# A change to a kernel

A Trainium2 kernel in raw Bass. Each change is traced through the code before it is run; then its result is given, and at the end why.

## The inputs

From the reference program:

~~~python
D_MODEL = 1024
BATCH = 1
SEQ = 256
DEPTH = 2
HEAD_DIM = 64
N_HEADS = D_MODEL // HEAD_DIM
SB_HEADS = N_HEADS // 4
DIL_HEADS = N_HEADS - SB_HEADS
DIL_PATTERNS = ((128, 1), (512, 4), (2048, 16))
DIL_GROUP_HEADS = DIL_HEADS // len(DIL_PATTERNS)
OUT_WIDTH = (SB_HEADS + DIL_GROUP_HEADS) * HEAD_DIM
BLOCK = 128
N_BUCKETS = 32
MAX_DISTANCE = 2048
D_FF = 2816
RWKV_HEAD = 64
RWKV_HEADS = D_MODEL // RWKV_HEAD
D_DECAY_LORA = 64
D_AAA_LORA = 64
D_GATE_LORA = 160
NORM_EPS = 1e-6
GN_EPS = 64e-5
NEG_INF = -1e30
N_EVEN = (DEPTH + 1) // 2
N_ODD = DEPTH // 2
D_PLE = 256
D_POOL = 512
D_CONV = D_MODEL - D_POOL
POOL_WINDOWS = (2, 4, 8, 16)
N_POOL_GROUPS = len(POOL_WINDOWS)
POOL_GROUP_DIM = D_POOL // N_POOL_GROUPS
CONV_WIDTH = 31
D_IN_PROJ = D_POOL + 2 * D_CONV
D_FF_DENSE = 2816
N_EXPERTS = 8
TOP_K = 2
D_FF_EXPERT = 3584
N_DENSE = (DEPTH + 1) // 2
N_MOE = DEPTH // 2
DEEPNORM_ALPHA = (2.0 * DEPTH) ** 0.25
DEEPNORM_BETA = (8.0 * DEPTH) ** -0.25
def setup_inputs(seed=0):
    out = dict(first_inputs(seed))
    for name, value in second_inputs(seed + 1).items():
        if name != "x":
            out[name + "_2"] = value
    return out
def setup_inputs(seed=0):
    import zlib
    import numpy as np
    out = dict(_drawn_inputs(seed))
    spreads = {}
    factors = {'attn_q_norm': 7.901,
     'attn_k_norm': 7.716,
     'rw_w1': 8.0,
     'rw_w2': 8.0,
     'rw_a2': 2.903,
     'rw_kk': 80.579,
     'rw_lnx_b': 8.0,
     'pool_scale_2': 23.347,
     'conv_b_2': 6.582,
     'conv_ln_g_2': 27.573,
     'conv_ln_b_2': 29.994}
    for name, (base, spread) in spreads.items():
        noise = np.random.default_rng([zlib.crc32(name.encode()), seed]).standard_normal(out[name].shape)
        drawn = base * np.exp(spread * noise) if base else spread * noise
        out[name] = __import__('jax').numpy.asarray(drawn.astype(out[name].dtype))
    for name, factor in factors.items():
        out[name] = (out[name] * factor).astype(out[name].dtype)
    return out
~~~

## The kernel

This version passes the check below. Parts that the changes do not touch are left out, as marked.

~~~python
from contextlib import ExitStack
import numpy as np
import concourse.bass as bass
from concourse import mybir
F32 = mybir.dt.float32
F32R = mybir.dt.float32r
ALU = mybir.AluOpType
ACT = mybir.ActivationFunctionType
AX_X = mybir.AxisListType.X
P = 128
D = 1024
T = 256
KT = D // P
# ... lines 14 to 72 left out
        at = CONST_AT[name]
# ... lines 74 to 86 left out
    before = (row < col).astype(np.float32)
# ... lines 88 to 163 left out
    def step(self, name):
        self.count += 1
        if self.counted:
            assert self.value[name] == self.count, (name, self.value[name], self.count)
        else:
            assert name not in self.value, name
            self.value[name] = self.count
        return self.semaphore, 1
    def at(self, name):
        return self.semaphore, self.value[name] if self.counted else 1
    def recount(self):
        self.count, self.counted = 0, True
class Uncounted:
    def silent(self, *args, **kwargs):
        return self
    matmul = transpose = activation = copy = mul = tensor_tensor = tensor_scalar = tensor_tensor_scan = silent
# ... lines 180 to 185 left out
        self.hidden = track(f"{name}_hidden_done")
        self.down = track(f"{name}_down_done")
class Kernel:
    def __init__(self, nc, ctx, dram, out):
# ... lines 190 to 205 left out
        source, scratch = sb_rounded("source", 2 * KT * T)
        self.source = source[:, 0:KT * T], source[:, KT * T:2 * KT * T]
        self.source_scratch = scratch[:, 0:KT * T], scratch[:, KT * T:2 * KT * T]
        self.source_pairs = source
        hidden_hi, self.hidden_scratch = sb_rounded("hidden_hi", 4 * T)
        self.hidden = hidden_hi, sb("hidden_lo", 4 * T, F32R)
        self.x = sb("x_T", KT * T)
        at = nc.sbuf_base
        self.xn = sb("normed_T", KT * T)
        other_hi = nc.alloc_sbuf_tensor_at("other_source_hi", [P, KT * T], F32R, offset=at)
        at = nc.sbuf_base
# ... lines 217 to 229 left out
        self.bank = [ctx.enter_context(nc.psum_tensor(f"bank{i}", [P, 512], F32)) for i in range(8)]
# ... lines 231 to 244 left out
        self.src_hi, self.src = track("source_hi_ready"), track("source_ready")
# ... lines 246 to 249 left out
        self.at_mm, self.at_act = track("attn_products_done"), track("attn_scalar_done")
# ... lines 251 to 272 left out
        self.unit = {(name, i): n for n, (name, i, _) in enumerate(stream)}
# ... lines 274 to 284 left out
        self.slot, self.landing, self.before = [], [], []
# ... lines 286 to 309 left out
        at = CONST_AT[name]
# ... lines 311 to 313 left out
    def raw_unit(self, name, i, rows=P, cols=UNIT):
        return self.raw_slots[self.slot[self.unit[name, i]]][0:rows, 0:cols]
    def weights(self, j):
        at = slice((j % HALVES) * HALF, (j % HALVES + 1) * HALF)
# ... lines 318 to 320 left out
def blk(tile, k, w=T):
    return tile[:, k * w:(k + 1) * w]
# ... lines 323 to 325 left out
def ahead(k, name, i, part, done, most=HALVES):
    n = k.unit[name, i]
    if part is None:
        before = [j for j, (m, _) in enumerate(k.halves) if m < n]
# ... lines 330 to 335 left out
def split_hi(k, name, i, part=None, most=HALVES):
    for j in ahead(k, name, i, part, k.hi_done, most):
# ... lines 338 to 343 left out
        k.act.copy(k.weights(j)[0], raw_half(k, j)).then_inc(k.w_hi_ready, 1)
        k.hi_done = j + 1
def split_lo(k, name, i, part=None, most=HALVES):
    for j in ahead(k, name, i, part, k.lo_done, most):
        hi, lo = k.weights(j)
        k.dve.wait_ge(k.w_hi_ready, j + 1)
        k.dve.tensor_tensor(lo, raw_half(k, j), hi.bitcast(F32), ALU.subtract).then_inc(k.w_ready, 1)
# ... lines 351 to 356 left out
def mm3(k, dst, w, at, src, src_at, start, stop, shared, moving_weights=False):
    for i, (a, b) in enumerate(((0, 0), (0, 1), (1, 0))):
        lhsT, rhs = (src[b][:, src_at], w[a][:, at]) if moving_weights else (w[a][:, at], src[b][:, src_at])
        ins = mm(k, dst, lhsT, rhs, start and i == 0, stop and i == 2, shared)
    return ins
def source_hi(k, fill, i, piece, width=T, src_hi=None):
    src_hi = src_hi or k.src_hi
    k.act.copy(blk(k.source[0], i, width), piece).then_inc(*src_hi.step((fill, i)))
def source_lo(k, fill, i, piece, width=T, src_hi=None, src=None):
    src_hi, src = src_hi or k.src_hi, src or k.src
    k.dve.wait_ge(*src_hi.at((fill, i)))
    k.dve.tensor_tensor(blk(k.source[1], i, width), piece, blk(k.source[0], i, width).bitcast(F32),
                        ALU.subtract).then_inc(*src.step((fill, i)))
# ... lines 370 to 399 left out
def centre_vector(k, f, z, n_k):
    k.dve.wait_ge(*k.norm_roots.at((f, "mean")))
    for i in range(n_k):
        k.dve.tensor_tensor(blk(z, i), blk(z, i), k.mean[:, :], ALU.subtract).then_inc(*k.normed.step((f, "centred", i)))
# ... lines 404 to 421 left out
    at = ROWS_AT[f]
    return k.arena[:, at:at + D], k.arena[:, at + D:at + 2 * D]
def norm_rows_load(k, f):
    at, (name, layer) = ROWS_AT[f], f
# ... lines 426 to 437 left out
def token_norm_vector(k, f, z, centred, ready, by_halves=False):
# ... lines 439 to 446 left out
    def scale(q):
        tt, c = divmod(q, 2)
        k.dve.wait_ge(*k.normed.at((f, "moments", tt)))
        k.dve.scalar_tensor_tensor(quarter(centred, q), z(q), n.mean[tt], quarter(gain, c), ALU.subtract, ALU.mult)\
# ... lines 451 to 509 left out
def turned_low_vector(k, fill, f, banks, bias, high, low, kt):
    k.dve.wait_ge(*k.src_hi.at((fill, kt | 1)))
    k.dve.scalar_tensor_tensor(low(kt), turned(k, banks, kt), k.col(bias, f[1] * KT + kt), high(kt).bitcast(F32),
                               ALU.add, ALU.subtract).then_inc(*k.src.step((fill, kt)))
# ... lines 514 to 524 left out
def split_x_scalar(k, fill, x_ready, f, src_hi=None):
    for i in range(KT):
        k.act.wait_ge(*x_ready.at((f, i)))
        source_hi(k, fill, i, blk(k.x, i), src_hi=src_hi)
def split_x_vector(k, fill, src_hi=None, src=None, residual=None):
    for i in range(KT):
        if residual is not None and i % (KT // 2) == 0:
            residual(range(i, i + KT // 2))
        source_lo(k, fill, i, blk(k.x, i), src_hi=src_hi, src=src)
def both_parts(k, bank, w, j, tiles, ready):
    for kt, at in tiles:
# ... lines 536 to 538 left out
    for kt, at in tiles:
# ... lines 540 to 543 left out
def ffn_tensor(k, f, tr, names, first, n, late=False):
    gate_name, up_name, down_name = names
    for i in range(n):
        banks = unit_banks(k, i)
        for part, name in ((0, gate_name), (1, up_name)):
            for s in range(2):
                j = k.half[name, first + i, s]
                k.pe.wait_ge(k.w_hi_ready, j + 1)
                for b in range(2):
# ... lines 553 to 556 left out
                    tiles = [(s * KT // 2 + k4, slice(k4 * CHUNK + b * P, k4 * CHUNK + (b + 1) * P)) for k4 in range(KT // 2)]
                    awaited = i == 0 and part == 0 and b == 0
                    ins = both_parts(k, banks[b][part], k.weights(j), j, tiles,
                                     lambda kt: k.pe.wait_ge(*k.src.at((f, kt))) if awaited else None)
# ... lines 561 to 578 left out
def down_tokens_tensor(k, f, tr, name, first, i, n, with_x=False):
    for b in range(2):
# ... lines 581 to 588 left out
        for q in range(4):
            tt, c = divmod(q, 2)
            at = (2 * (i % 2) + b) * T + tt * P
            ins = mm3(k, k.bank[q][:, :], k.weights(j), slice(c * WIDE, (c + 1) * WIDE), k.hidden, slice(at, at + P),
                      i == 0 and b == 0 and not with_x, False, True, True)
        ins.then_inc(k.w_read, 1)
def last_down_tokens_tensor(k, f, tr, name, u, i):
# ... lines 596 to 598 left out
    for q in range(4):
        tt, c = divmod(q, 2)
        for b in range(2):
            at = (2 * (i % 2) + b) * T + tt * P
            ins = mm3(k, k.bank[q][:, :], k.weights(halves[b]), slice(c * WIDE, (c + 1) * WIDE), k.hidden, slice(at, at + P),
                      False, b == 1, True, True)
        ins.then_inc(*tr.down.step((f, q)))
def down_tensor(k, f, tr, name, first, i, n):
    for b in range(2):
# ... lines 608 to 612 left out
        for c in range(KT):
            at = (2 * (i % 2) + b) * T
            ins = mm3(k, k.bank[c // 2][:, (c % 2) * T:(c % 2 + 1) * T], k.weights(j), slice(c * P, (c + 1) * P),
                      k.hidden, slice(at, at + T), i == 0 and b == 0 and c % 2 == 0, i == n - 1 and b == 1, True)
# ... lines 617 to 619 left out
def ffn_scalar(k, f, tr, names, first, n, late=False):
# ... lines 621 to 626 left out
    def low(i, b, tile, part):
        bank = unit_banks(k, i)[b][part]
        k.act.copy(blk(tile, 2 * (i % 2) + b), bank[:, T:2 * T]).then_inc(*tr.gates.step((f, i, b, ("gate", "up")[part])))
    for i in range(n):
# ... lines 631 to 645 left out
        for b in range(2):
# ... lines 647 to 650 left out
            k.act.copy(blk(k.hidden[0], j), blk(k.act_buf, j)).then_inc(*tr.gates.step((f, i, b, "hi")))
# ... lines 652 to 658 left out
def ffn_vector(k, f, tr, names, first, n, late=False):
# ... lines 660 to 669 left out
    for i in range(n):
# ... lines 671 to 693 left out
        for b in range(2):
            j = 2 * (i % 2) + b
            k.dve.wait_ge(*tr.gates.at((f, i, b, "hi")))
            k.dve.tensor_tensor(blk(k.hidden[1], j), blk(k.act_buf, j), blk(k.hidden[0], j).bitcast(F32), ALU.subtract)\
# ... lines 698 to 723 left out
def half_ffn_scalar(k, which, before):
    f = f"half{which}"
    for i in range(KT):
# ... lines 727 to 735 left out
        k.act.activation(ffn_source(k, 0, i), blk(k.x, i), ACT.Copy,
                         scale=k.col("ffn_norm", which * KT + i)).then_inc(*k.src_hi.step((f, i)))
# ... lines 738 to 745 left out
def half_ffn_vector(k, which, residual=None):
    f = f"half{which}"
    for i in range(KT):
        if residual is not None and i in (0, KT // 2):
# ... lines 750 to 754 left out
        k.dve.wait_ge(*k.src_hi.at((f, i)))
        k.dve.scalar_tensor_tensor(ffn_source(k, 1, i), blk(k.x, i), k.col("ffn_norm", which * KT + i),
                                   ffn_source(k, 0, i).bitcast(F32), ALU.mult, ALU.subtract)\
            .then_inc(*k.src.step((f, i)))
# ... lines 759 to 769 left out
def project_tensor(k, name, i, bank, fill=None, tokens_first=False, between=None, blocks=1):
    for s in range(2):
        jh = k.half[name, i, s]
        k.pe.wait_ge(k.w_ready, jh + 1)
        for j in range(2):
            for k4 in range(KT // 2):
                kt = s * KT // 2 + k4
                if fill is not None and j == 0:
                    k.pe.wait_ge(*k.src.at((fill, kt // blocks)))
                at, src_at = slice(k4 * CHUNK + j * P, k4 * CHUNK + (j + 1) * P), slice(kt * T, (kt + 1) * T)
                if tokens_first:
                    at = slice(k4 * CHUNK, (k4 + 1) * CHUNK)
                    src_at = slice(kt * T + j * P, kt * T + (j + 1) * P)
                ins = mm3(k, k.bank[bank][:, j * T:(j + 1) * T], k.weights(jh), at, k.source, src_at,
# ... lines 784 to 787 left out
class AttentionTiles:
    def __init__(self, k):
        A = KT * T
        self.Q, self.K, self.V = k.arena[:, 0:A], k.arena[:, A:2 * A], k.arena[:, 2 * A:3 * A]
        at = 3 * A
# ... lines 793 to 798 left out
        self.merged = k.arena[:, at:at + 4 * T]
# ... lines 800 to 805 left out
    def unit(self, i):
        tile, block = (self.Q, 2 * (i - 2)) if i < 6 else (self.K, 2 * (i - 5))
        return tile[:, block * T:(block + 2) * T]
    def norm_tiles(self, i):
        return [self.work[:, (2 * (i - 3) + j) % 4 * 2 * T:((2 * (i - 3) + j) % 4 + 1) * 2 * T] for j in range(2)]
    def task(self, j, tt):
        return self.slot[2 * (j % 2) + 1 - tt]
NORM_AFTER = {5: (3, 4), 6: (5,), 7: (6,), 8: (7,), 9: (8,)}
BY_TOKENS = (2, 9, 10, 11)
# ... lines 815 to 821 stand in the diff
    return i - 4 if i < 6 else i - 2
def task_banks(k, j, tt):
    return [k.bank[b] for b in TASK_BANKS[j % 2, tt]]
def attention_tensor(k):
    a = AttentionTiles(k)
    for i in range(12):
        if i >= 4:
            n = unit_before(i)
            k.pe.wait_ge(*(k.at_dve if n < 2 else k.at_act).at(("unit", n)))
# ... lines 831 to 847 left out
            for h in range(SB_HEADS):
                stick_values_tensor(k, a, h)
        if i == 10:
            dilated_logits_tensor(k, a, 0)
    dilated_turn_tensor(k, a, 0)
    attention_out_tensor(k, 0, 0, range(0, 4))
    dilated_values_tensor(k, a, 0)
# ... lines 855 to 862 stand in the diff
    for tt in range(TT):
        k.pe.wait_ge(*k.at_act.at(("values", 2, tt)))
    for s in range(2):
        attention_out_tensor(k, 0, s, range(4, KT))
    dilated_values_tensor(k, a, 3)
    for s in range(2):
        attention_out_tensor(k, 1, s, range(KT))
# ... lines 870 to 880 stand in the diff
        ins.then_inc(k.w_read, 1)
def token_sums_tensor(k):
    bank = k.bank[SUMS_BANK]
    k.pe.wait_ge(*k.square_sum.at(("attn", 1)))
    mm(k, bank[:, 0:T], k.con("ones"), blk(k.sq, 0), True, True)
    for tt in range(TT):
        ins = mm(k, bank[:, T + tt:T + tt + 1], k.sq[:, tt * P:(tt + 1) * P], k.con("ones")[:, 0:1], True, True)
    ins.then_inc(*k.norm_sums.step(("attn", "square")))
def stick_scores_tensor(k, a, h):
    rows, block, bank = slice(HEAD * (h % 2), HEAD * (h % 2) + HEAD), h // 2, k.bank[h]
    k.pe.wait_ge(*k.at_dve.at(("unit", 1)))
# ... lines 892 to 897 left out
    bank, plus, between = k.bank[h], a.slot[h][:, N_LOGIT:2 * N_LOGIT], a.slot[h][:, 2 * N_LOGIT:3 * N_LOGIT]
# ... lines 899 to 904 left out
def stick_values_tensor(k, a, h):
    rows, bank, wt = slice(HEAD * (h % 2), HEAD * (h % 2) + HEAD), k.bank[h], a.slot[h][:, 3 * N_LOGIT:4 * N_LOGIT]
    k.pe.wait_ge(*k.at_act.at(("unit", 2)))
    k.pe.wait_ge(*k.at_dve.at(("weights", h)))
    mm(k, bank[rows, 0:T], a.V[:, h * HEAD:(h + 1) * HEAD], wt[:, 0:T], True, False, True)
    mm(k, bank[rows, P:T], a.V[:, D + h * HEAD:D + (h + 1) * HEAD], wt[:, T:N_LOGIT], False, True, True)\
        .then_inc(*k.at_mm.step(("stick_values", h)))
def dilated_logits_tensor(k, a, j):
    rows = slice(HEAD * (j % 2), HEAD * (j % 2) + HEAD)
    if j == 0:
        k.pe.wait_ge(*k.at_dve.at(("normed", 8)))
        k.pe.wait_ge(*k.at_act.at(("stick_values", SB_HEADS - 1)))
    for tt in (1, 0):
        n_keys = P * (tt + 1)
        per_bank = min(N_GROUPS, 512 // n_keys)
        if j >= 2:
            k.pe.wait_ge(*k.at_act.at(("values", j - 2, tt)))
# ... lines 922 to 937 left out
def dilated_values_tensor(k, a, j):
    rows = slice(HEAD * (j % 2), HEAD * (j % 2) + HEAD)
    for tt in (1, 0):
        n, pt = N_GROUPS * (tt + 1), a.task(j, tt)[:, N_GROUPS * T:2 * N_GROUPS * T]
        k.pe.wait_ge(*k.at_act.at(("turned", j, tt, (n - 1) // 4)))
        for p in range(n):
            g, s_tile = p // (tt + 1), p % (tt + 1)
            head = SB_HEADS + GROUP_HEADS * g + j
            ins = mm(k, task_banks(k, j, tt)[0][rows, 0:P],
# ... lines 947 to 952 stand in the diff
def attention_scalar(k):
    a = AttentionTiles(k)
    for i in range(KT):
        k.act.wait_ge(*k.x_added.at(("half0", i)))
        k.act.activation(blk(k.source[0], i), blk(k.x, i), ACT.Copy, scale=k.col("mix_norm", i))\
            .then_inc(*k.src_hi.step(("attn", i)))
    squares_scalar(k, "attn", k.x, KT, lambda i: None)
    k.act.mul(a.minus, k.con("ident"), -1.0).then_inc(*k.at_act.step("minus"))
    for i in range(12):
        split_hi(k, "attn_w_in", i, 0)
        if i == 3:
            for h in range(SB_HEADS):
                soft = a.slot[h][:, 0:N_LOGIT]
                k.act.wait_ge(*k.at_act.at(("exp", h)))
                k.act.activation(soft, soft, ACT.Ln, bias=k.con("one"), scale=1.0).then_inc(*k.at_act.step(("ln", h)))
# ... lines 968 to 974 left out
        bank = k.bank[unit_bank(i)]
        if i in BY_TOKENS:
# ... lines 977 to 983 left out
            ins.then_inc(*k.at_act.step(("unit", i)))
        elif i >= 2:
            k.act.wait_ge(*k.taken("attn_w_in", i))
            k.act.copy(a.unit(i), bank[:, :])
            if i >= 7:
                k.act.wait_ge(*k.at_mm.at(("head_sum", i - 4)))
            k.act.activation(head_square(k, i), bank[:, :], ACT.Square).then_inc(*k.at_act.step(("unit", i)))
        if i == 2:
            for h in range(SB_HEADS):
                soft = a.slot[h][:, 0:N_LOGIT]
                k.act.wait_ge(*k.at_mm.at(("stick", h)))
                k.act.activation(soft, k.bank[h][:, 0:N_LOGIT], ACT.Abs).then_inc(*k.at_act.step(("abs", h)))
            for h in range(SB_HEADS):
                soft = a.slot[h][:, 0:N_LOGIT]
                k.act.wait_ge(*k.at_act.at(("abs", h)))
                k.act.activation(soft, soft, ACT.Exp, scale=-1.0).then_inc(*k.at_act.step(("exp", h)))
        if i == 4:
            for h in range(SB_HEADS):
                k.act.wait_ge(*k.at_mm.at(("after", h)))
                k.act.activation(a.slot[h][:, 3 * N_LOGIT:4 * N_LOGIT], k.bank[h][:, 0:N_LOGIT], ACT.Exp)\
                    .then_inc(*k.at_act.step(("weights", h)))
        for u in NORM_AFTER.get(i, ()):
# ... lines 1006 to 1009 left out
            k.act.activation(first, k.bank[6 + u % 2][:, :], ACT.Abs_reciprocal_sqrt, scale=1.0 / HEAD)\
                .then_inc(*k.at_act.step(("first", u)))
            k.act.wait_ge(*k.at_act.at(("first", u)))
            k.act.activation(square, first, ACT.Square).then_inc(*k.at_act.step(("root", u)))
        if i == 5:
            for h in range(SB_HEADS):
                rows = slice(HEAD * (h % 2), HEAD * (h % 2) + HEAD)
# ... lines 1017 to 1025 stand in the diff
            dilated_exp_scalar(k, a, j + 1)
        rows = slice(HEAD * (j % 2), HEAD * (j % 2) + HEAD)
        for tt in (1, 0):
            at = (2 + j // 2) * T + tt * P
            k.act.wait_ge(*k.at_mm.at(("values", j, tt)))
            k.act.copy(a.merged[rows, at:at + P], task_banks(k, j, tt)[0][rows, 0:P])\
# ... lines 1032 to 1038 stand in the diff
    for tt in (1, 0):
        width, w4 = N_GROUPS * P * (tt + 1), a.task(j, tt)
        small = w4[:, 2 * N_GROUPS * T:2 * N_GROUPS * T + 4]
        k.act.wait_ge(*k.at_dve.at(("least", j, tt)))
        k.act.activation(w4[:, 0:width], w4[:, 0:width], ACT.Exp, bias=small[:, 1:2], scale=1.0,
                         accum_out=small[:, 2:3]).then_inc(*k.at_act.step(("exp", j, tt)))
def dilated_turn_scalar(k, a, j):
    for tt in (1, 0):
        n, pt = N_GROUPS * (tt + 1), a.task(j, tt)[:, N_GROUPS * T:2 * N_GROUPS * T]
        for p0 in range(0, n, 4):
            m = min(4, n - p0)
            k.act.wait_ge(*k.at_mm.at(("turned", j, tt, p0 // 4)))
            k.act.copy(pt[:, p0 * P:(p0 + m) * P], task_banks(k, j, tt)[p0 // 4][:, 0:m * P])\
                .then_inc(*k.at_act.step(("turned", j, tt, p0 // 4)))
def attention_vector(k):
    a = AttentionTiles(k)
    for i in range(KT):
        if i % (KT // 2) == 0:
            half_ffn_residual(k, 0, range(i, i + KT // 2))
        k.dve.wait_ge(*k.src_hi.at(("attn", i)))
        k.dve.scalar_tensor_tensor(blk(k.source[1], i), blk(k.x, i), k.col("mix_norm", i),
                                   blk(k.source[0], i).bitcast(F32), ALU.mult, ALU.subtract)\
            .then_inc(*k.src.step(("attn", i)))
    for i in range(12):
        split_lo(k, "attn_w_in", i, 0)
        if i == 3:
            k.dve.wait_ge(k.tables_landed, 48)
            for h in range(SB_HEADS):
                soft, plus, between = (a.slot[h][:, n * N_LOGIT:(n + 1) * N_LOGIT] for n in range(3))
                k.dve.wait_ge(*k.at_act.at(("ln", h)))
# ... lines 1069 to 1073 left out
                k.dve.scalar_tensor_tensor(between, plus, -1.0, a.smask, ALU.mult, ALU.mult)\
                    .then_inc(*k.at_dve.step(("between", h)))
        if i == 5:
            for h in range(SB_HEADS):
                wt = a.slot[h][:, 3 * N_LOGIT:4 * N_LOGIT]
                k.dve.wait_ge(*k.at_act.at(("weights", h)))
                k.dve.tensor_tensor(wt, wt, a.smask, ALU.mult).then_inc(*k.at_dve.step(("weights", h)))
        if i == 11:
# ... lines 1082 to 1087 stand in the diff
            k.dve.reciprocal(a.rstd_of_token, a.std_of_token).then_inc(*k.normed.step(("attn", "rstd_of_token")))
            for u, tile in ((0, a.Q), (1, a.K)):
                for b in range(2):
                    ins = k.dve.scalar_tensor_tensor(blk(tile, b), blk(k.bank[unit_bank(u)], b), SCALE if u == 0 else 1.0,
                                                     k.rstd[:, :], ALU.mult, ALU.mult)
                ins.then_inc(*k.at_dve.step(("unit", u)))
            k.dve.scalar_tensor_tensor(a.least_square, k.std[:, :], 1e-6, k.std[:, :], ALU.mult, ALU.mult)\
                .then_inc(*k.normed.step(("attn", "least_square")))
        for u in NORM_AFTER.get(i, ()):
            first, square = a.norm_tiles(u)
            unit = a.unit(u)
            k.dve.wait_ge(*k.at_act.at(("root", u)))
            k.dve.scalar_tensor_tensor(square, k.bank[6 + u % 2][:, :], -0.5 / HEAD, square, ALU.mult, ALU.mult)\
                .then_inc(*k.at_dve.step(("step", u)))
            k.dve.wait_ge(*k.at_dve.at(("step", u)))
            k.dve.scalar_tensor_tensor(first, square, 1.5, first, ALU.add, ALU.mult).then_inc(*k.at_dve.step(("root", u)))
            k.dve.wait_ge(*k.at_dve.at(("root", u)))
            k.dve.scalar_tensor_tensor(unit, unit, k.col("attn_q_norm" if u < 6 else "attn_k_norm"), first, ALU.mult,
# ... lines 1106 to 1120 stand in the diff
    for c in blocks:
        if c == KT - 2:
            k.dve.wait_ge(*k.taken("attn_w_out", 1))
        elif c % 2 == 0:
            k.dve.wait_ge(*k.at_mm.at(("out", c // 2)))
        k.dve.scalar_tensor_tensor(blk(k.x, c), k.bank[OUT_BANKS[c // 2]][:, (c % 2) * T:(c % 2 + 1) * T], 1.0, blk(k.x, c),
                                   ALU.mult, ALU.add).then_inc(*k.x_added.step(("attn", c)))
# ... lines 1128 to 1144 left out
def dilated_share_vector(k, a, j):
    for tt in (1, 0):
        width, w4 = N_GROUPS * P * (tt + 1), a.task(j, tt)
        small = w4[:, 2 * N_GROUPS * T:2 * N_GROUPS * T + 4]
        k.dve.wait_ge(*k.at_act.at(("exp", j, tt)))
# ... lines 1150 to 1153 left out
def attention_gpsimd(k):
# ... lines 1155 to 1166 left out
    for u in range(3, 9):
        square = head_square(k, u).rearrange("p (b t) -> p b t", b=2)
        least = a.least_square.rearrange("p (o t) -> p o t", o=1).to_broadcast([P, 2, T])
        k.pool.wait_ge(*k.at_act.at(("unit", u)))
# ... lines 1171 to 1180 left out
        at = 9 * A
# ... lines 1182 to 1209 left out
def claim_bank(k, use):
    n = RW_USES.index(use)
    if n >= 4:
        earlier = RW_USES[n - 4]
        if earlier[0] == "inv":
            k.pe.wait_ge(*k.rw_pre_dve.at(("unit", earlier[1])))
# ... lines 1216 to 1226 left out
def rwkv_project_tensor(k, t, use, name, u, which):
    w = k.raw_unit(name, u)
    k.pe.wait_ge(*k.landed(k.unit[name, u]))
    bank = claim_bank(k, (use, u))
# ... lines 1231 to 1241 left out
    bank = claim_bank(k, ("norm", u))
# ... lines 1243 to 1247 left out
    bank = claim_bank(k, ("inv", u))
# ... lines 1249 to 1253 left out
    bank = claim_bank(k, ("bonus", u))
# ... lines 1255 to 1258 left out
    bank = claim_bank(k, ("turn", u))
# ... lines 1260 to 1265 left out
def gate_out_tensor(k, t):
    w = k.raw_unit("gate_out", 0)
    k.pe.wait_ge(*k.landed(k.unit["gate_out", 0]))
    k.pe.wait_ge(*k.rw_act.at(("gate_in", 0)))
    for c in range(0, KT, 2):
        bank = claim_bank(k, ("gate", c // 2))
# ... lines 1272 to 1278 left out
def wo_tensor(k, t, u, blocks):
    w = k.raw_unit("rw_wo", u)
    if 0 in blocks:
        k.pe.wait_ge(*k.landed(k.unit["rw_wo", u]))
# ... lines 1283 to 1315 left out
def rwkv_tensor(k):
# ... lines 1317 to 1320 left out
    k.pe.wait_ge(*k.landed(k.unit["lora_in", 0]))
# ... lines 1322 to 1329 left out
    k.pe.wait_ge(*k.landed(k.unit["lora_out", 0]))
# ... lines 1331 to 1362 left out
def values_scalar(k, t, u):
# ... lines 1364 to 1366 left out
    k.act.copy(t.v[u % 2], use_bank(k, ("V", u))[:, :]).then_inc(*k.rw_act.step(("V", u)))
def turned_scalar(k, t, u):
    k.act.wait_ge(*k.rw_mm.at(("turn", u)))
    k.act.copy(unit_of(t.VN, u), use_bank(k, ("turn", u))[:, :]).then_inc(*k.rw_act.step(("turn", u)))
def keys_scalar(k, t, u):
    k.act.wait_ge(*k.raw_taken.at(("rw_wk", u)))
    k.act.copy(unit_of(t.kx, u), use_bank(k, ("K", u))[:, :]).then_inc(*k.rw_act.step(("K", u)))
# ... lines 1374 to 1379 left out
def rate_scalar(k, t, u):
    k.act.wait_ge(*k.raw_taken.at(("rw_wr", u)))
    k.act.copy(unit_of(t.r, u), use_bank(k, ("R", u))[:, :]).then_inc(*k.rw_act.step(("R", u)))
def gate_scalar(k, t, c):
    k.act.wait_ge(*(k.raw_taken.at(("gate_out", 0)) if c == 3 else k.rw_mm.at(("gate", c))))
    k.act.copy(unit_of(t.g, c), use_bank(k, ("gate", c))[:, :]).then_inc(*k.rw_act.step(("gate", c)))
# ... lines 1386 to 1388 left out
    at = 64 + which * KT + kt
# ... lines 1390 to 1399 left out
        k.act.activation(blk(t.xm[which], kt), blk(k.xn, kt), ACT.Copy, scale=kept_share(k, which, kt))\
# ... lines 1401 to 1480 left out
def key_scaled_vector(k, t, u):
    dve, ve = k.dve, k.rw_pre_dve
    dve.wait_ge(*k.rw_mm.at(("inv", u)))
    dve.tensor_tensor(t.kk, t.kk, use_bank(k, ("inv", u))[:, :], ALU.mult).then_inc(*ve.step(("unit", u)))
    dve.wait_ge(*ve.at(("unit", u)))
# ... lines 1486 to 1516 left out
def rwkv_vector(k):
# ... lines 1518 to 1538 left out
    for u in range(UNITS):
# ... lines 1540 to 1544 left out
        dve.tensor_tensor(unit_of(t.ld, u), unit_of(t.cum, u), unit_of(t.ld, u), ALU.subtract)\
# ... lines 1546 to 1548 left out
    for step in (key_inverse_vector, key_scaled_vector, decayed_vector, rate_key_vector, rate_grown_vector, key_shrunk_vector):
# ... lines 1550 to 1588 left out
def part(i):
    return slice(i * HEAD, (i + 1) * HEAD)
# ... lines 1591 to 1597 left out
        at = 4 * N_MAT * C
# ... lines 1599 to 1604 left out
        self.S = [t.states[:, (slot * 4 + i) * HEAD:(slot * 4 + i + 1) * HEAD] for i in range(4)]
# ... lines 1606 to 1612 left out
def chunk_columns(s, c):
    return slice(s * P + c * C, s * P + (c + 1) * C)
# ... lines 1615 to 1618 left out
def pair_tensor(k, t, kt, slot):
# ... lines 1620 to 1626 left out
    for s in range(TT):
        for i, src in enumerate((z.bt, z.kt_)):
            for h, c in QUADRANTS:
                at = (2 * s + i) * P
                mm(k, z.b[h][part(c), at:at + P].rearrange("p (w t) -> p w t", w=2), src[part(h), chunk_columns(s, c)],
# ... lines 1632 to 1646 left out
    for li, size in enumerate(LEVELS):
# ... lines 1648 to 1662 left out
        elif 1 < li < 4:
            dst, src = (("BH", z.bt), ("KH", z.kt_))[li - 2]
            pe.wait_ge(*g.at((kt, dst)))
            for s in range(TT):
                ins = pe.transpose(b1[:, s * P:(s + 1) * P], src[:, s * P:(s + 1) * P], ident)
# ... lines 1668 to 1729 left out
def pair_scalar(k, t, kt, slot):
# ... lines 1731 to 1737 left out
    for li, size in enumerate(LEVELS):
        act.wait_ge(*p.at((kt, "x", li)))
        act.copy(half_columns(z.X[li], size, 0), dense(b0[:, 0:N_MAT * C // 2], size)).then_inc(*a.step((kt, "X", li)))
        if 0 < li < 4:
            name, dst = (("Xs", z.Xs), ("BH", z.BH), ("KH", z.KH))[li - 1]
            act.wait_ge(*p.at((kt, name)))
            act.copy(dst, b1[:, 0:T]).then_inc(*a.step((kt, name)))
        yield
        yield
    for n in range(4):
# ... lines 1748 to 1751 left out
        act.copy(z.U[part(c), s * P:(s + 1) * P], b1[part(c), 0:P]).then_inc(*a.step((kt, "U", n)))
        yield
        if n == 0:
            act.wait_ge(*p.at((kt, "S", 1)))
            act.copy(z.S[1], b0[:, 0:HEAD]).then_inc(*a.step((kt, "S", 1)))
        if n == 3:
            act.wait_ge(*p.at((kt, "y_states")))
            act.copy(z.y, b0[:, 0:T]).then_inc(*a.step((kt, "y")))
# ... lines 1760 to 1783 left out
        for to, at, mask in ((z.Ti, 0, 8), (z.TiT, P, 2)):
# ... lines 1785 to 1790 left out
    earlier = finish_vector(k, t, kt - PAIRS, slot) if kt >= PAIRS else None
# ... lines 1792 to 1854 left out
def pair_gpsimd(k, t, kt, slot):
# ... lines 1856 to 1859 left out
    def hat(src, name):
        src3 = src.rearrange("p (c t) -> p c t", t=C)
# ... lines 1862 to 1878 left out
    at = ARENA - 4 * TE_TAPS * P
# ... lines 1880 to 1888 left out
        at = 0
# ... lines 1890 to 1918 left out
def mixer_tensor(k, layer):
# ... lines 1920 to 1926 left out
    k.pe.wait_ge(*k.landed(k.unit["pool_w_2", layer]))
# ... lines 1928 to 1952 left out
    for half in range(2):
        j = k.half["conv_pw_2", layer, half]
        k.pe.wait_ge(k.w_ready, j + 1)
        for c in range(4):
            for k2 in range(2):
                kt = 2 * half + k2
                if c == 0:
                    k.pe.wait_ge(*k.src.at((f, kt)))
                at = k2 * 512 + c * P
                ins = mm3(k, k.bank[6 + c // 2][:, (c % 2) * T:(c % 2 + 1) * T], k.weights(j), slice(at, at + P),
                          k.source, slice((4 + kt) * T, (5 + kt) * T), kt == 0 and c % 2 == 0, kt == 3, True)
# ... lines 1964 to 1970 left out
    k.pe.wait_ge(*k.src.at((("point", layer), 1)))
    for q in range(4):
        tt, c = divmod(q, 2)
        for s in range(2):
            at = (6 + s) * T + tt * P
            ins = mm3(k, k.bank[q][:, :], k.weights(halves[s]), slice(c * WIDE, (c + 1) * WIDE), k.source, slice(at, at + P),
# ... lines 1977 to 1980 left out
def mixer_out_tensor(k, layer, v, s, fill):
    j, kt = k.half["w_out_2", 4 * layer + v, s], 2 * v + s
    k.pe.wait_ge(k.w_ready, j + 1)
    k.pe.wait_ge(*k.src.at((fill, 3 if v < 2 else 0)))
    for q in range(4):
        tt, c = divmod(q, 2)
        at = kt * T + tt * P
        ins = mm3(k, k.bank[q][:, :], k.weights(j), slice(c * WIDE, (c + 1) * WIDE), k.source, slice(at, at + P),
                  kt == 0, False, True, True)
    ins.then_inc(k.w_read, 1)
def mixer_scalar(k, layer):
# ... lines 1992 to 1999 left out
    for q, u in enumerate(IN_ORDER):
        split_both(split_hi, k, "w_in_2", 6 * layer + u)
        bank, two = k.bank[4 + q % 4], slice(2 * (u % 2) * T, 2 * (u % 2) * T + 2 * T)
        k.act.wait_ge(*k.taken("w_in_2", 6 * layer + u))
        if u < 2:
            k.act.wait_ge(*k.mix_pool.at((layer, "zeroed")))
            ins = k.act.copy(t.up[:, 2 * u:2 * u + 2, PAD_POOL:UP], bank[:, :].rearrange("p (g t) -> p g t", g=2))
        elif u < 4:
            ins = k.act.copy(t.val[:, two], bank[:, :])
# ... lines 2009 to 2012 left out
    for g in range(4):
        k.act.wait_ge(*(k.mix_mm.at((layer, "pool", g)) if g < 3 else k.raw_taken.at(("pool_w_2", layer))))
        k.act.activation(blk(k.source[0], g), k.bank[g][:, 0:T], ACT.Copy, scale=k.col("pool_scale_2", layer * 4 + g))\
            .then_inc(*k.src_hi.step((("pool", layer), g)))
# ... lines 2017 to 2024 left out
    for g in range(4):
        k.act.wait_ge(*k.mix_dve.at((layer, "scaled", g)))
        k.act.activation(blk(t.y, g), blk(t.y, g), ACT.Silu, bias=k.col("conv_ln_b_2", layer * 4 + g), scale=1.0)\
            .then_inc(*k.mix_act.step((layer, "silu", g)))
        k.act.wait_ge(*k.mix_act.at((layer, "silu", g)))
        k.act.copy(blk(k.source[0], 4 + g), blk(t.y, g)).then_inc(*k.src_hi.step((f, g)))
    split_hi(k, "w_out_2", 4 * layer + 1, 1)
    split_both(split_hi, k, "conv_pw_2", layer)
    for u in range(2):
        k.act.wait_ge(*(k.mix_mm.at((layer, "point")) if u == 0 else k.taken("conv_pw_2", layer)))
        k.act.copy(blk(k.source[0], 2 + u, 2 * T), k.bank[6 + u][:, :]).then_inc(*k.src_hi.step((("point", layer), u)))
    split_both(split_hi, k, "w_out_2", 4 * layer + 2)
    k.act.wait_ge(k.p_landed, 16 * (layer + 1))
    k.act.copy(k.p_parts[0], p_tile(k)).then_inc(*k.src_hi.step(("p", layer)))
# ... lines 2039 to 2044 left out
    if layer == 0:
        token_turned_scalar(k, f, LN1_BANKS, "ln1_b_2", lambda i: ffn_source(k, 0, i), lambda i: k.src_hi.step(("dense", i)))
# ... lines 2047 to 2068 left out
def mixer_vector(k, layer):
# ... lines 2070 to 2086 left out
    for g in range(4):
        k.dve.wait_ge(*k.src_hi.at((("pool", layer), g)))
        k.dve.scalar_tensor_tensor(blk(k.source[1], g), k.bank[g][:, 0:T], k.col("pool_scale_2", layer * 4 + g),
                                   blk(k.source[0], g).bitcast(F32), ALU.mult, ALU.subtract)\
            .then_inc(*k.src.step((("pool", layer), g)))
# ... lines 2092 to 2107 left out
    for g in range(4):
        k.dve.wait_ge(*k.src_hi.at((f, g)))
        k.dve.tensor_tensor(blk(k.source[1], 4 + g), blk(t.y, g), blk(k.source[0], 4 + g).bitcast(F32), ALU.subtract)\
            .then_inc(*k.src.step((f, g)))
# ... lines 2112 to 2116 left out
    k.dve.wait_ge(*k.src_hi.at(("p", layer)))
    k.dve.tensor_tensor(k.p_parts[1], p_tile(k), k.p_parts[0].bitcast(F32), ALU.subtract).then_inc(*k.src.step(("p", layer)))
# ... lines 2119 to 2127 left out
def source_lo_wide(k, fill, i, at, piece):
    k.dve.wait_ge(*k.src_hi.at((fill, i)))
    k.dve.tensor_tensor(blk(k.source[1], at, 2 * T), piece, blk(k.source[0], at, 2 * T).bitcast(F32), ALU.subtract)\
        .then_inc(*k.src.step((fill, i)))
def mixer_gpsimd(k, layer):
# ... lines 2133 to 2157 left out
    k.pool.tensor_tensor(t.dd, t.dd, t.up[:, :, PAD_POOL:UP], ALU.subtract).then_inc(*k.mix_pool.step((layer, "dd")))
# ... lines 2159 to 2168 left out
def per_layer_input_tensor(k, layer, s, taken):
    j = k.half["ple_w_2", layer, s]
    k.pe.wait_ge(k.w_ready, j + 1)
    k.pe.wait_ge(*k.src.at(("p", layer)))
    for q in range(4):
        tt, c = divmod(q, 2)
        at = s * T + tt * P
        ins = mm3(k, k.bank[PLE_BANKS[layer][q]][:, :], k.weights(j), slice(c * WIDE, (c + 1) * WIDE), k.p_parts,
                  slice(at, at + P), s == 0, s == 1, True, True)
    if taken:
        ins.then_inc(k.w_read, taken)
def gate_products_tensor(k, layer, u, s, tt):
    c, j, ins = u // 2, k.half["ple_gate_w_2", 4 * layer + u, s], None
    for k2 in range(2):
        kt = 4 * (u % 2) + 2 * s + k2
        at = kt * T + tt * P
        ins = mm3(k, k.bank[GATE_BANKS[layer][2 * tt + c]][:, :], k.weights(j), slice(k2 * WIDE, (k2 + 1) * WIDE), k.source,
                  slice(at, at + P), kt == 0, kt == KT - 1, True, True)
    return ins
def per_layer_tensor(k, layer):
    f = ("ln2", layer)
    token_norm_tensor(k, f, (dense_z, moe_z)[layer](k), gate_turn_banks(layer))
    for u in range(3):
        for s in range(2):
            k.pe.wait_ge(k.w_ready, k.half["ple_gate_w_2", 4 * layer + u, s] + 1)
            if u < 2:
                k.pe.wait_ge(*k.src.at((f, 3 if u == 0 else 5 + 2 * s)))
# ... lines 2196 to 2219 left out
def per_layer_scalar(k, layer):
# ... lines 2221 to 2227 left out
    token_turned_scalar(k, f, banks, "ln2_b_2", lambda i: blk(k.source[0], i), lambda i: k.src_hi.step((f, i)))
# ... lines 2229 to 2239 left out
    if layer == 0:
        for pair in range(KT // 2):
            k.act.wait_ge(*k.mix_mm.at(("x", pair)))
            k.act.copy(blk(k.source[0], pair, 2 * T), k.bank[banks[pair]][:, :]).then_inc(*k.src_hi.step((("mix", 1), pair)))
def per_layer_vector(k, layer):
# ... lines 2245 to 2250 left out
        at = lambda q: 2 * (q % 2) + q // 2
        token_norm_vector(k, f, lambda q: k.bank[SUM_BANKS[at(q)]][:, :], z, lambda q: k.dve.wait_ge(k.moe_summed, at(q) + 1), True)
    for kt in range(KT):
        turned_low_vector(k, f, f, banks, "ln2_b_2", lambda i: blk(k.source[0], i), lambda i: blk(k.source[1], i), kt)
# ... lines 2255 to 2277 left out
class MoeTiles:
    def __init__(self, k):
# ... lines 2280 to 2286 left out
        self.earlier, self.ramp = k.arena[:, 4352:4352 + P], k.arena[:, 4352 + P:4352 + 2 * P]
# ... lines 2288 to 2292 left out
        self.tokens = [k.source, k.other_source]
# ... lines 2294 to 2306 left out
    at = PARAM_AT["router_w_2"]
# ... lines 2308 to 2314 left out
    ones, bank = k.con("ones"), k.bank[4]
# ... lines 2316 to 2322 left out
def route_scalar(k):
    t = MoeTiles(k)
    for q in range(4):
        k.act.wait_ge(*k.x_normed.at((("ln1", 1), q)))
        k.act.copy(quarter(t.x_own[0], q), quarter(k.x, q)).then_inc(*k.own_act.step(("x", q)))
# ... lines 2328 to 2331 left out
def route_vector(k, tile_limit):
# ... lines 2333 to 2351 left out
    k.dve.tensor_tensor(dif, m2, m1, ALU.subtract).then_inc(*k.route_dve.step("difference"))
# ... lines 2353 to 2382 left out
def either(k, engine, begin, all_way, own_way, begin_inside=False):
    before, steps_before = (k.hi_done, k.lo_done), k.own_mm.count
# ... lines 2385 to 2398 left out
    after = k.hi_done, k.lo_done
# ... lines 2400 to 2407 left out
def all_products_tensor(k, i):
    tr = k.all
    banks = [k.bank[4 + 2 * (i % 2)], k.bank[5 + 2 * (i % 2)]]
    for q in range(4):
        j = k.half[EXPERT_IN, 2 * i + q // 2, q % 2]
        k.pe.wait_ge(k.w_ready, j + 1)
        for b in range(2):
            if q == 0 and i >= 2:
                k.pe.wait_ge(*tr.hidden.at(("all", i - 2, b, "bank")))
            for k2 in range(2):
# ... lines 2418 to 2420 left out
                for part in range(2):
                    at = k2 * 2 * CHUNK + part * CHUNK + b * P
                    ins = mm3(k, banks[b][:, part * T:(part + 1) * T], k.weights(j), slice(at, at + P), k.source,
                              slice(kt * T, (kt + 1) * T), kt == 0 and part == 0, kt == KT - 1, True)
# ... lines 2425 to 2455 left out
def all_scalar(k):
# ... lines 2457 to 2459 left out
    k.act.copy(t.gT, k.bank[6][0:E, 0:T]).then_inc(*k.spread_act.step("turned"))
    for e in range(0, E, 2):
        k.act.wait_ge(*k.spread_mm.at(e))
        k.act.copy(t.wide[:, e * T:(e + 2) * T], k.bank[4 + e // 2 % 2][:, :]).then_inc(*k.spread_act.step(e))
    norm_rows_load(k, ("ln2", 1))
    for i in range(KT):
        source_hi(k, "all", i, blk(k.sq, i), src_hi=k.all_src_hi)
    n = E * EXPERT_UNITS
    tr = k.all
    for i in range(n):
        for u in (2 * i, 2 * i + 1):
            split_both(split_hi, k, EXPERT_IN, u)
        for b in range(2):
# ... lines 2473 to 2481 left out
            k.act.copy(blk(k.hidden[0], j), piece).then_inc(*tr.gates.step(("all", i, b, "hi")))
# ... lines 2483 to 2486 left out
def all_vector(k):
    t = MoeTiles(k)
    k.dve.wait_ge(*k.own_dve.at(("gathered", 0, 3)))
    for i in range(KT):
        source_lo(k, "all", i, blk(k.sq, i), src_hi=k.all_src_hi, src=k.all_src)
# ... lines 2492 to 2494 left out
    for i in range(n):
        for u in (2 * i, 2 * i + 1):
            split_both(split_lo, k, EXPERT_IN, u)
        for b in range(2):
# ... lines 2499 to 2506 left out
            k.dve.tensor_tensor(blk(k.hidden[1], j), piece, blk(k.hidden[0], j).bitcast(F32), ALU.subtract)\
# ... lines 2508 to 2537 left out
def own_x_vector(k, t, q):
    k.dve.wait_ge(*k.own_act.at(("x", q)))
    k.dve.tensor_tensor(quarter(t.x_own[1], q), quarter(k.x, q), quarter(t.x_own[0], q).bitcast(F32), ALU.subtract)\
# ... lines 2541 to 2567 left out
        bank, at = banks.next(sc.at(("back", e))), e % 2 * P
# ... lines 2569 to 2574 left out
def own_gather_scalar(k, t, p, spare):
# ... lines 2576 to 2578 left out
    for i in range(4):
        spare += 1
        k.act.wait_ge(*mt.at(("gathered", p, i, 0)))
        k.act.copy(blk(t.tokens[p % 2][0], i, 2 * T), k.bank[6 + spare % 2][:, :]).then_inc(*sc.step(("gathered", p, i)))
    for e in (2 * p, 2 * p + 1):
        spare += 1
        k.act.wait_ge(*mt.at(("back", e)))
        bank = k.bank[6 + spare % 2]
        k.act.copy(t.own_gate[e % 4], bank[:, T:T + 1])
        k.act.copy(t.back[e % 4], bank[:, 0:T]).then_inc(*sc.step(("back", e)))
    return spare
def own_pick_vector(k, t, p):
# ... lines 2591 to 2595 left out
    for tt in range(TT):
        for e in (2 * p, 2 * p + 1):
            at, c = tt * T + e % 2 * P, slice(tt * E + e, tt * E + e + 1)
# ... lines 2599 to 2608 left out
def own_tensor(k):
# ... lines 2610 to 2614 left out
    def products(n, part):
        e, i = divmod(n, EXPERT_UNITS)
        bank = k.bank[4 + n % 2]
        for s in range(2):
# ... lines 2619 to 2623 left out
            for k2 in range(2):
                kt = 4 * part + 2 * s + k2
                at = kt * T + e % 2 * P
                ins = mm3(k, bank[:, :], k.weights(j), slice(k2 * 2 * CHUNK, (k2 + 1) * 2 * CHUNK),
                          t.tokens[e // 2 % 2], slice(at, at + P), kt == 0, kt == KT - 1, False, True)
# ... lines 2629 to 2631 left out
        bank = spare_bank(ve.at(("hidden", n)))
# ... lines 2633 to 2635 left out
    def down(n):
        e, i = divmod(n, EXPERT_UNITS)
        y0 = 2 * (e % 2)
        for s in range(2):
# ... lines 2640 to 2644 left out
            for c in range(2):
                at = n % 2 * T + s * P
                ins = mm3(k, k.bank[y0 + c][:, :], k.weights(j), slice(c * 512, (c + 1) * 512), k.hidden,
                          slice(at, at + P), i == 0 and s == 0, i == EXPERT_UNITS - 1 and s == 1, True, True)
            ins.then_inc(k.w_read, 1)
    def last_down():
# ... lines 2651 to 2653 left out
        for c in range(2):
            for s in range(2):
                at = last % 2 * T + s * P
                ins = mm3(k, k.bank[2 * ((E - 1) % 2) + c][:, :], k.weights(halves[s]), slice(c * 512, (c + 1) * 512),
                          k.hidden, slice(at, at + P), False, s == 1, True, True)
            ins.then_inc(*mt.step(f"y{c}"))
    def last_scatter():
        e, before = E - 1, SCATTER_AFTER[E - 1] - 1
# ... lines 2662 to 2676 left out
        bank, group = spare_bank(ve.at(("z", g, u))), SCATTERED[g]
# ... lines 2678 to 2706 left out
def own_scalar(k):
# ... lines 2708 to 2710 left out
    def turn(n, spare):
# ... lines 2712 to 2715 left out
        k.act.copy(blk(k.hidden[0], n % 2), k.bank[6 + spare % 2][:, 0:T]).then_inc(*sc.step(("hidden", n)))
# ... lines 2717 to 2754 left out
def own_vector(k):
# ... lines 2756 to 2758 left out
    def turn(n, spare):
        spare += 1
        k.dve.wait_ge(*sc.at(("hidden", n)))
        k.dve.tensor_tensor(blk(k.hidden[1], n % 2), k.bank[6 + spare % 2][:, 0:T],
                            blk(k.hidden[0], n % 2).bitcast(F32), ALU.subtract).then_inc(*ve.step(("hidden", n)))
        return spare
    def y_low(e, c):
        q, at = e % 2, slice(c * 512, (c + 1) * 512)
        k.dve.wait_ge(*sc.at(("y", e, c)))
        k.dve.scalar_tensor_tensor(t.y_own[q][1][:, at], k.bank[2 * q + c][:, :], t.own_gate[e % 4],
                                   t.y_own[q][0][:, at].bitcast(F32), ALU.mult, ALU.subtract)\
# ... lines 2770 to 2821 left out
def scalar_program(k):
# ... lines 2823 to 2830 left out
    k.act.copy(k.std[:, 0:1], k.mean[:, 0:1])
# ... lines 2832 to 2878 left out
def sync_program(k):
    for n, (name, i, _) in enumerate(k.stream):
# ... lines 2881 to 2892 left out
        src = k.dram[name][i]
        rows, cols = src.shape
        if n == 0:
            k.sp.dma_start(k.raw_slots[0][:, 0:HALF], src[:, 0:HALF]).then_inc(k.first_landed, 16)
            k.sp.dma_start(k.raw_slots[0][:, HALF:UNIT], src[:, HALF:UNIT]).then_inc(k.slot_landed[0], 16)
            continue
        k.sp.dma_start(k.raw_slots[k.slot[n]][0:rows, 0:cols], src).then_inc(k.slot_landed[k.slot[n]], 16)
# ... lines 2900 to 2969 left out
def kernel(**inputs):
# ... lines 2971 to 2974 left out
    dram = {name: nc.dram_tensor(f"in_{name}", a.shape, mybir.dt.from_np(a.dtype), kind="ExternalInput").ap()
# ... lines 2976 to 2980 left out
~~~

## The check

Each version is built for the chip and then run in the instruction-level simulator with its race detector on. The run must end, and the outputs must be finite and agree with the reference within bounds. A version can fail by a data race, a semaphore race, a deadlock, NaN or inf, wrong values, a read of memory that it has not written, or a refusal by the build. The simulator fills memory that was never written with NaN and refuses most reads of bytes that still belong to an earlier tile. The race detector takes semaphore waits and drains, with what follows from them, as order. Queue order serves between TensorE's matmuls and transposes, except in the row-tile case below; on another engine it does not order a compute instruction's write after an earlier compute instruction's read, whatever the distance. It also counts as data races, when nothing orders them, two engines on one PSUM bank and 32-partition quadrant, reads included; two matmuls from different row tiles of one tiling mode into one bank and quadrant; and two Pool instructions in which different Q7 cores both read or both write the same 16 partitions, the cores being counted from each operand's start partition. A wait on an engine's compute instruction covers its earlier compute instructions. Most reads of SBUF or PSUM bytes last written under another tensor's name are refused, padding included.

## Change 1, to the kernel above

~~~diff
--- before.py
+++ after.py
@@ -815,7 +815,6 @@
 SUMS_BANK = 3
 TASK_BANKS = {(0, 1): (0, 1), (0, 0): (2,), (1, 1): (6, 7), (1, 0): (3,)}
 OUT_BANKS = (4, 5, 0, 1)
-MERGED_AT = KT // 2
 def unit_bank(i):
     return 4 + (i if i < 4 else i % 2)
 def unit_before(i):
@@ -855,8 +854,8 @@
     dilated_turn_tensor(k, a, 1)
     dilated_logits_tensor(k, a, 2)
     dilated_values_tensor(k, a, 1)
+    attention_out_tensor(k, 0, 1, range(0, 4))
     dilated_logits_tensor(k, a, 3)
-    attention_out_tensor(k, 0, 1, range(0, 4))
     dilated_turn_tensor(k, a, 2)
     dilated_values_tensor(k, a, 2)
     dilated_turn_tensor(k, a, 3)
@@ -870,11 +869,13 @@
 def attention_out_tensor(k, u, s, blocks):
     j = k.half["attn_w_out", u, s]
     k.pe.wait_ge(k.w_ready, j + 1)
-    k.pe.wait_ge(*k.src.at(("merged", MERGED_AT + 2 * u + s)))
-    at = slice((MERGED_AT + 2 * u + s) * T, (MERGED_AT + 2 * u + s + 1) * T)
+    k.pe.wait_ge(*k.src.at(("merged", 2 * u + s)))
+    at = slice((2 * u + s) * T, (2 * u + s + 1) * T)
     for c in blocks:
+        if u == 0 and s == 0 and c in (0, 2):
+            k.pe.wait_ge(*k.at_act.at(("unit", 10 + c // 2)))
         ins = mm3(k, k.bank[OUT_BANKS[c // 2]][:, (c % 2) * T:(c % 2 + 1) * T], k.weights(j), slice(c * P, (c + 1) * P),
-                  k.source, at, u == 0 and s == 0 and c % 2 == 0, u == 1 and s == 1, True)
+                  k.hidden, at, u == 0 and s == 0 and c % 2 == 0, u == 1 and s == 1, True)
         if u == 1 and s == 1 and c % 2 and c < KT - 1:
             ins.then_inc(*k.at_mm.step(("out", c // 2)))
     if KT - 1 in blocks:
@@ -947,6 +948,12 @@
                      a.V[:, s_tile * D + head * HEAD:s_tile * D + (head + 1) * HEAD], pt[:, p * P:(p + 1) * P],
                      p == 0, p == n - 1)
         ins.then_inc(*k.at_mm.step(("values", j, tt)))
+def merged_hi_scalar(k, a, i):
+    k.act.copy(blk(k.hidden[0], i), blk(a.merged, i)).then_inc(*k.src_hi.step(("merged", i)))
+def merged_lo_vector(k, a, i):
+    k.dve.wait_ge(*k.src_hi.at(("merged", i)))
+    k.dve.tensor_tensor(blk(k.hidden[1], i), blk(a.merged, i), blk(k.hidden[0], i).bitcast(F32), ALU.subtract)\
+        .then_inc(*k.src.step(("merged", i)))
 def head_square(k, u):
     i = (u - 3) % 4
     return k.sq[:, i * 2 * T:(i + 1) * 2 * T]
@@ -1017,9 +1024,10 @@
                 k.act.wait_ge(*k.at_mm.at(("stick_values", h)))
                 k.act.copy(a.merged[rows, h // 2 * T:(h // 2 + 1) * T], k.bank[h][rows, 0:T])\
                     .then_inc(*k.at_act.step(("stick_values", h)))
-    for i in range(2):
-        k.act.wait_ge(*k.at_act.at(("stick_values", 2 * i + 1)))
-        source_hi(k, "merged", MERGED_AT + i, blk(a.merged, i))
+        if i == 9:
+            for h in range(2):
+                k.act.wait_ge(*k.at_act.at(("stick_values", 2 * h + 1)))
+                merged_hi_scalar(k, a, h)
     for j in range(GROUP_HEADS):
         dilated_turn_scalar(k, a, j)
         if j + 1 < GROUP_HEADS:
@@ -1032,7 +1040,7 @@
                 .then_inc(*k.at_act.step(("values", j, tt)))
         if j % 2:
             k.act.wait_ge(*k.at_act.at(("values", j, 0)))
-            source_hi(k, "merged", MERGED_AT + 2 + j // 2, blk(a.merged, 2 + j // 2))
+            merged_hi_scalar(k, a, 2 + j // 2)
     for u in range(2):
         split_both(split_hi, k, "attn_w_out", u)
 def dilated_exp_scalar(k, a, j):
@@ -1082,6 +1090,9 @@
             k.dve.wait_ge(*k.at_pool.at("bias"))
             dilated_logits_vector(k, a, 0)
         split_lo(k, "attn_w_in", i, 1)
+        if i == 10:
+            for h in range(2):
+                merged_lo_vector(k, a, h)
         if i == 1:
             root_vector(k, "attn")
             k.dve.wait_ge(*k.norm_roots.at(("attn", "std_of_token")))
@@ -1106,15 +1117,13 @@
                                        ALU.mult).then_inc(*k.at_dve.step(("normed", u)))
     dilated_share_vector(k, a, 0)
     dilated_logits_vector(k, a, 1)
-    for i in range(2):
-        source_lo(k, "merged", MERGED_AT + i, blk(a.merged, i))
     dilated_share_vector(k, a, 1)
     dilated_logits_vector(k, a, 2)
     dilated_share_vector(k, a, 2)
     dilated_logits_vector(k, a, 3)
-    source_lo(k, "merged", MERGED_AT + 2, blk(a.merged, 2))
+    merged_lo_vector(k, a, 2)
     dilated_share_vector(k, a, 3)
-    source_lo(k, "merged", MERGED_AT + 3, blk(a.merged, 3))
+    merged_lo_vector(k, a, 3)
     split_both(split_lo, k, "attn_w_out", 0)
     split_lo(k, "attn_w_out", 1, 0)
 def attention_residual(k, blocks):
~~~

### Trace

1. The hunks, in the diff's order.
 - `MERGED_AT` goes, so the merged fill is numbered 0..3 instead of 4..7.
 - `attention_out_tensor(k, 0, 1, range(0, 4))` moves ahead of `dilated_logits_tensor(k, a, 3)`. It touches banks 4 and 5.
 - `attention_out_tensor` reads `k.hidden` at column `(2u+s)*T` and gains waits on `at_act` for ("unit", 10) and ("unit", 11).
 - New `merged_hi_scalar` and `merged_lo_vector` write `k.hidden[0]` and `k.hidden[1]` and step `src_hi` and `src`.
 - The ACT copies of merged blocks 0 and 1 move into the unit loop at i == 9. Blocks 2 and 3 use the new helper.
 - The DVE subtractions of blocks 0 and 1 move into the loop at i == 10.
 - The DVE subtractions of blocks 2 and 3 keep their places with the new helper.

2. Names and extents. `src.at(("merged", 2*u+s))` uses indices 0, 1, 2, 3. The helpers step 0, 1 at i == 9 (ACT) and i == 10 (DVE), then 2 and 3. ACT calls `merged_hi_scalar(k, a, 2 + j // 2)` at j = 1 and j = 3, giving 2 and 3. Each name is stepped once per engine, and each semaphore has one stepping engine here. `hidden_hi` and `hidden_lo` are `4 * T` columns wide, so block 3 covers columns 768 to 1023 of 1024. In bounds.

3. Operand legality. Both hidden parts serve `down_tensor` through `mm3`, so the lo tile is F32R by its declaration and the hi tile has the same PE role. ACT copies SBUF `a.merged` to SBUF, and DVE subtracts two SBUF inputs, all on 128 partitions from partition 0. Both start in quadrant 0, so the Trainium skill's Vector-engine warning about inputs in different quadrants is not touched. Closed.

4. Does the new ACT write of `k.hidden[0]` race with reads from the first half-FFN? PE read it as the down operand, and DVE read it when forming the lo part. `attention_scalar` begins with `k.act.wait_ge(*k.x_added.at(("half0", i)))` for i = 0..7. Those increments come from DVE's residual, which consumes the finished down products. The last of them follows every hidden read, by PE (in order) and by DVE (earlier on its own queue). ACT passes all eight before i == 9. Ordered.

5. The same for DVE's write of `k.hidden[1]`. DVE runs `half_ffn_residual(k, 0, ...)` for blocks 0..3 and 4..7 before its own unit loop, so it too has followed the down products. The exact wait inside that helper is left out, but accumulation over the last hidden unit ends every output block, so a residual of a finished block needs PE past its hidden reads of that block. ACT's and DVE's later steps are behind PE's further attention products as well: by i == 9, PE has run units whose order lies after half0. Ordered.

6. Who writes `a.merged` before the i == 9 copy? At i == 5, ACT copies `a.merged[rows, h // 2 * T:...]` for h = 0..3, rows 0..63 for even h and 64..127 for odd. Blocks 0 and 1 are whole after h = 1 and h = 3. The new code waits on ("stick_values", 1) for block 0 and ("stick_values", 3) for block 1. A wait on an engine's compute instruction covers its earlier compute instructions, so h = 0 and h = 2 are covered. Complete.

7. Can the DVE wait at i == 10 stall the loop? ACT reaches the i == 9 copy with only stick values, stepped at i == 5, in front of it. DVE's `merged_lo_vector` waits for that copy and nothing later. DVE has not reached its own NORM step of i == 10, and ACT's i == 9 code does not need it. No cycle.

8. The lo part reads `blk(a.merged, i)` and `blk(k.hidden[0], i)`, both written by ACT no later than the awaited `src_hi` step. PE waits on `src`, stepped by DVE after it waited on `src_hi`, so PE also has the hi part by transitivity. Closed for all four blocks. For block 2, j = 1 gives both row halves: ACT waits on ("values", 1, 0), its last copy of j = 1, with j = 0 earlier on ACT. Block 3 is the same with j = 3.

9. Banks 4 and 5. `unit_bank(10)` is 4 and `unit_bank(11)` is 5. `OUT_BANKS` is (4, 5, 0, 1), so c = 0, 1 write bank 4 and c = 2, 3 write bank 5. Formerly the merged copy stood after ACT's whole loop, so the `src` wait implied that ACT had read units 10 and 11. Now block 0 is ready from i == 10, and that implication is lost. Is it replaced? `u == 0 and s == 0 and c in (0, 2)` waits on unit 10 before c = 0 and unit 11 before c = 2. Both units are in `BY_TOKENS`, whose ACT branch ends with `ins.then_inc(*k.at_act.step(("unit", i)))`, covering earlier reads. Bank 5 may still be read by ACT while PE writes bank 4, which is a different bank. DVE's printed reads of `k.bank[unit_bank(u)]` are u = 0, 1 at i == 1, long before. Closed.

10. The later calls: (0, 1) on c = 0..3 follows (0, 0) on PE. c = 4..7 write banks 0 and 1 after the unchanged waits on ("values", 2, tt). The start flag still falls on c even of (0, 0), and stop on (1, 1). Nothing between touches banks 4 and 5: task banks are 0, 1, 2, 3, 6, 7.

11. Does the moved call deadlock? PE now waits for `w_ready` of half (attn_w_out, 0, 1) and for merged 1 before issuing logits 3. Merged 1 comes at i == 10. The only printed `split_lo` of attn_w_out is at the end of `attention_vector`, after `dilated_logits_vector(k, a, 3)`, which consumes logits 3. If that were where the half is first split, PE and DVE would wait on each other.

12. Test step 11 against the earlier order. The old (0, 1) call stood before `dilated_turn_tensor(k, a, 2)` and hence before values 3. ACT's printed split of attn_w_out follows its copy of values 3, and `dilated_turn_scalar` and `dilated_exp_scalar` hold no split. So the earlier order could only run if ACT split this half inside its unit loop, that is, `ahead` runs beyond the named unit. DVE's end split follows merged 3, which also needs values 3, so DVE too splits it earlier. The body of `ahead` and parts of the DVE helpers are left out. Since `split_lo` uses the same `ahead`, its natural place is DVE's i == 11 call, ahead of all four share and logits steps. A place only inside `dilated_logits_vector` of 3 is not excluded by print, but nothing points to it. The (0, 0) half is already needed before logits 2. No cycle is shown.

13. PE before logits 3 also needs ("values", 1, tt) from ACT, unchanged. The moved products need no result of task 2 or 3. Closed.

14. Reuse of hidden afterwards. The next FFN's hidden writes follow its own gate products, which PE issues after the attention output, so those writes follow PE's reads. `hidden_scratch` names the same bytes as the hi tile. Its users, and the tile layout of `AttentionTiles` in part, are left out, so an overlap there cannot be tested. The printed tiles Q, K, V and merged lie in `k.arena`, and squares lie in `k.sq`.

15. Weighing. The riskiest new access is PE's first output product into bank 5, no longer behind ACT's whole loop, closed by `k.pe.wait_ge(*k.at_act.at(("unit", 10 + c // 2)))`. The new hidden writes close on the half0 `x_added` waits. Residual doubt lies in the unseen users of `hidden_scratch` and the unseen split-ahead. The forecast is that the version passes.

Verdict before the run: it passes the check (chance of passing: 82 in 100).

### Result

The version passed the check. It also gave the right result on a Trainium2 chip.

## Why change 1 passed

A near version failed with a data race:

~~~text
PsumBankConflict: PSUM bank conflict (core 0): PE WRITE(bank5) and the earlier Activation READ(bank5) both use PSUM bank 5, partitions 0-31, and nothing orders them: the earlier instruction is Activation instruction #279 and engine PE is only synchronized with Activation instructions through #277.
Prior Instruction I-33185 : ACT Activation out=[dt.float32@arena_set+5888:[[23296, 128], [1, 256]]] in=[dt.float32@bank5_set+256:[[512, 128], [1, 256]], 0, dt.float32@mean_set+3:[[256, 128], [1, 1]], 0] func=ActivationFunctionType.Copy  update:S[attn_scalar_done]++1
[cut]
~~~

From that version to this one:

~~~diff
--- before.py
+++ after.py
@@ -873,4 +873,6 @@
     at = slice((2 * u + s) * T, (2 * u + s + 1) * T)
     for c in blocks:
+        if u == 0 and s == 0 and c in (0, 2):
+            k.pe.wait_ge(*k.at_act.at(("unit", 10 + c // 2)))
         ins = mm3(k, k.bank[OUT_BANKS[c // 2]][:, (c % 2) * T:(c % 2 + 1) * T], k.weights(j), slice(c * P, (c + 1) * P),
                   k.hidden, at, u == 0 and s == 0 and c % 2 == 0, u == 1 and s == 1, True)
~~~

The weakest place is PE's first output products into banks 4 and 5. `unit_bank(10)` is 4 and `unit_bank(11)` is 5, and `OUT_BANKS` starts with 4 and 5. ACT empties both units there late in its loop. ACT's copies of merged blocks 0 and 1 now sit at i == 9, so the `src` wait on merged block 0 no longer implies that ACT has finished units 10 and 11. `k.pe.wait_ge(*k.at_act.at(("unit", 10 + c // 2)))` restores this: c = 0 waits for unit 10 before bank 4, c = 2 for unit 11 before bank 5.

The near version lacks just this wait. Its message names a PE write to bank 5 against ACT instruction #279 reading bank 5 columns 256 to 511 into arena column 5888. That is `a.V` at 4096, plus D = 1024, plus 768: the second token tile of unit 11. PE was ordered only through #277. The cut message names no conflict on bank 4, so the need for the c = 0 wait is not shown.

The rule is in the check and the Trainium skill's PSUM page: two engines on one bank and quadrant need an order, reads included. That page describes wrong data and an error on the chip; the near version on a chip is not run.

The trace in hindsight. The forecast was right. Step 9 decided it: it saw the lost ordering and closed it with the new wait, the very lines the near version lacks. Step 7 is false in two phrases. "its own NORM step of i == 10" does not exist: `NORM_AFTER` has keys 5 to 9. And "with only stick values, stepped at i == 5, in front of it" omits ACT's norm for u = 8, `NORM_AFTER[9]`, in the same trip before the copy. Its finding of no cycle stands. Steps 5, 12 and 14 rested on left-out lines; step 12's place for the split was a guess. The pass settles, for the simulator, the doubts about deadlock in steps 11 and 12 and about `hidden_scratch` in step 14; the chip run gave the right result too.

To carry over. When a producer is moved earlier in a loop, check which bank reads its old position implicitly ordered for the consumer, and find an explicit wait for each bank the consumer then overwrites.
